# A change to a kernel

A Trainium2 kernel in raw Bass. Each change is traced through the code before it is run; then its result is given, and at the end why.

## The inputs

From the reference program:

~~~python
D_MODEL = 1024
BATCH = 1
SEQ = 256
DEPTH = 2
N_MEM = 256
HEAD_DIM = 64
ROT_DIM = HEAD_DIM // 4
ROPE_THETA = 500000.0
MEM_HEADS = 4
MEM_WIDTH = MEM_HEADS * HEAD_DIM
MIX_WIDTH = D_MODEL
PRIMARY_WIDTH = MIX_WIDTH - MEM_WIDTH
NSA_HEADS = PRIMARY_WIDTH // HEAD_DIM
NSA_KV_GROUPS = 3
NSA_GROUP_SIZE = NSA_HEADS // NSA_KV_GROUPS
NSA_KV_WIDTH = NSA_KV_GROUPS * HEAD_DIM
CMP_BLOCK = 32
CMP_STRIDE = 16
CMP_HIDDEN = 256
SEL_BLOCK = 64
SEL_TOPK = 16
WINDOW = 512
Q_BLOCK = 64
NSA_IN = PRIMARY_WIDTH + 6 * NSA_KV_WIDTH + 3 * NSA_HEADS + MEM_WIDTH
RWKV_HEADS = PRIMARY_WIDTH // HEAD_DIM
DECAY_LORA = 64
AAA_LORA = 64
GATE_LORA = 128
RWKV_SHIFT_W = 3 * PRIMARY_WIDTH + DECAY_LORA + AAA_LORA + GATE_LORA
RWKV_IN = RWKV_SHIFT_W + MEM_WIDTH
RWKV_GN_EPS = HEAD_DIM * 1e-5
FFN_HIDDEN = ((8 * D_MODEL + 3 * 256 - 1) // (3 * 256)) * 256
NORM_EPS = 1e-6
NEG = -1e30
FORCE = 1e6
kernel_name = 'hybrid_nsa_rwkv7_memory_trunk'
~~~

The reference program's inputs, by name, type and shape:

~~~text
x: float32 [1, 256, 1024]
mem: float32 [1, 256, 1024]
positions: int32 [1, 256]
mem_norm_g: float32 [1024]
w_mem_kv: float32 [1024, 512]
pre_mix_g: float32 [2, 1024]
post_mix_g: float32 [2, 1024]
pre_ffn_g: float32 [2, 1024]
post_ffn_g: float32 [2, 1024]
w_out: float32 [2, 1024, 1024]
w_ffn_in: float32 [2, 1024, 5632]
w_ffn_out: float32 [2, 2816, 1024]
nsa_w_in: float32 [1, 1024, 2212]
nsa_gate_b: float32 [1, 36]
nsa_cmp_pos_k: float32 [1, 32, 64]
nsa_cmp_pos_v: float32 [1, 32, 64]
nsa_cmp_k_w1: float32 [1, 2048, 256]
nsa_cmp_k_w2: float32 [1, 256, 64]
nsa_cmp_v_w1: float32 [1, 2048, 256]
nsa_cmp_v_w2: float32 [1, 256, 64]
rwkv_w_in: float32 [1, 1024, 2816]
rwkv_mu: float32 [1, 2560]
rwkv_w0: float32 [1, 768]
rwkv_w2: float32 [1, 64, 768]
rwkv_a0: float32 [1, 768]
rwkv_a2: float32 [1, 64, 768]
rwkv_g2: float32 [1, 128, 768]
rwkv_k_k: float32 [1, 768]
rwkv_k_a: float32 [1, 768]
rwkv_r_k: float32 [1, 12, 64]
rwkv_ln_g: float32 [1, 768]
rwkv_ln_b: float32 [1, 768]
~~~

## The kernel

This version passes the check below. Parts that the changes do not touch are left out, as marked.

~~~python
from contextlib import ExitStack
import numpy as np
import concourse.bass as bass
from concourse import mybir
ALU = mybir.AluOpType
ACT = mybir.ActivationFunctionType
AX = mybir.AxisListType
F32 = mybir.dt.float32
F32R = mybir.dt.float32r
I32 = mybir.dt.int32
P = 128
D = 1024
SEQ = 256
# ... lines 14 to 41 left out
FT = PRIM // P
# ... lines 43 to 59 left out
RAW, SPL = 6, 5
AHEAD = SPL - 3
SLOTS = 3
PIECE = 2048
def weight_pieces(w_mem_kv, nsa_w_in, w1k, w1v, w_out, w_ffn_in, w_ffn_out, rwkv_w_in):
# ... lines 65 to 78 left out
    for layer in range(2):
# ... lines 80 to 87 left out
        for c in range(NFC):
            for part in range(2):
                out.append(kt_view(w_ffn_in[layer])[:, :, FFN * part + FC * c:FFN * part + FC * c + FC])
# ... lines 91 to 96 left out
def trunk(nc, x, mem, positions, mem_norm_g, w_mem_kv, pre_mix_g, post_mix_g, pre_ffn_g, post_ffn_g,
# ... lines 98 to 100 left out
    pieces, first = weight_pieces(w_mem_kv, nsa_w_in[0], nsa_cmp_k_w1[0], nsa_cmp_v_w1[0], w_out,
                                  w_ffn_in, w_ffn_out, rwkv_w_in[0])
    NPIECES = len(pieces)
    with ExitStack() as ctx:
# ... lines 105 to 116 left out
        w_lo = at(base[0], "w_lo", [P, RAW, PIECE], F32R)
        raw = put("w_raw", [P, RAW, PIECE])
        w_hi = put("w_hi", [P, SPL, PIECE], F32R)
# ... lines 120 to 245 left out
        psum = ctx.enter_context(nc.psum_tensor("ps", [P, 8, 512], F32))
        def sem(name):
            return ctx.enter_context(nc.semaphore(name))
        landed = [sem(f"w_landed{i}") for i in range(RAW)]
        hi_done = sem("w_hi_done")
        lo_done = sem("w_lo_done")
        used = sem("w_used")
# ... lines 253 to 276 left out
        a_sc, a_max, a_exp, a_coef, a_p, a_tp, a_ptA, a_ptD, a_pv, a_hi, a_lo = (
            sem("a_sc"), sem("a_max"), sem("a_exp"), sem("a_coef"), sem("a_p"), sem("a_tp"), sem("a_ptA"),
            sem("a_ptD"), sem("a_pv"), sem("a_hi"), sem("a_lo"))
# ... lines 280 to 306 left out
        def raw_view(i):
            src = pieces[i]
            return raw[:, i % RAW, 0:src.shape[1] * src.shape[2]].rearrange("p (k n) -> p k n", k=src.shape[1])
        def size(i):
            src = pieces[i]
            return src.shape[1] * src.shape[2]
        def kt_of(buf, i, k):
            src = pieces[i]
            n = src.shape[2]
            return buf[:, i % (RAW if buf is w_lo else SPL), k * n:(k + 1) * n]
        land_value, count = [], [0] * RAW
        for i in range(NPIECES):
            count[i % RAW] += 16
            land_value.append(count[i % RAW])
# ... lines 321 to 325 left out
        HALVES = [slice(0, D // 2), slice(D // 2, D)]
# ... lines 327 to 330 left out
        def tile(t):
            return slice(t * P, t * P + P)
        def quarter(m, t, k):
            bank = (turn_bank(m, t), acc_bank(m, t))[k // 4] + k // 2 % 2
            return psum[:, bank, k % 2 * P:k % 2 * P + P]
        def up_bank(c, part):
            return 6 - 2 * part if c % 2 else 2 * part
        NORM_COL = [A_MEMG, A_PREMIX, A_PREFFN, A_PREMIX + 8, A_PREFFN + 8]
        def rows(queue, dst, r, src):
            n = int(np.prod(src.shape)) // P
            v = src if len(src.shape) == 1 else src.rearrange("a b -> (a b)")
            queue.dma_start(dst[r:r + n, :], v.rearrange("(r p) -> r p", p=P)).then_inc(in_vec, 16)
        LOADS_A = [(rowsA, A_MEMG, mem_norm_g), (rowsA, A_PREMIX, pre_mix_g), (rowsA, A_PREFFN, pre_ffn_g),
                   (rowsA, A_POSK, nsa_cmp_pos_k[0]), (rowsA, A_POSV, nsa_cmp_pos_v[0])]
        LOADS_B = [(rowsB, B_MU, rwkv_mu[0]), (rowsB, B_W0, rwkv_w0[0]), (rowsB, B_A0, rwkv_a0[0]),
                   (rowsB, B_KK, rwkv_k_k[0]), (rowsB, B_KA, rwkv_k_a[0]), (rowsB, B_RK, rwkv_r_k[0]),
                   (rowsB, B_LNG, rwkv_ln_g[0]), (rowsB, B_LNB, rwkv_ln_b[0])]
        N_VEC = len(LOADS_A) + len(LOADS_B)
        @block.sync
        def _(sp):
            def load_piece(i):
                if i >= RAW:
                    sp.wait_ge(used, i - RAW + 1)
                sp.dma_start(raw_view(i), pieces[i]).then_inc(landed[i % RAW], 16)
            sp.dma_start(hn[:], mem[0].rearrange("(t p) d -> p t d", p=P)).then_inc(in_mem, 16)
            for item in LOADS_B:
                rows(sp, *item)
            load_piece(0)
            load_piece(1)
            sp.dma_start(h[:], x[0].rearrange("(t p) d -> p t d", p=P)).then_inc(in_x, 16)
            for i in range(2, NPIECES):
                load_piece(i)
            for t in range(TT):
                for i, half in enumerate(HALVES):
                    sp.wait_ge(p_h, 2 * TT * 3 + 2 * t + i + 1)
                    sp.dma_start(out[0, t * P:(t + 1) * P, half], h[:, t, half]).then_inc(stored, 16)
            sp.wait_ge(stored, 16 * 2 * TT)
        def rows_of(head):
            return slice(HD * (head % 2), HD * (head % 2) + HD)
        nsa_units = [(f, t, "nsa") for t in range(TT) for f in range(FT)]
        mem_units = [(f, t, "mem") for f in range(FT, KD) for t in range(TT)]
        UNITS = [mem_units + nsa_units, mem_units]
        UBASE = [0, len(nsa_units + mem_units)]
# ... lines 374 to 380 stand in the diff
            PASS_A.append((PASS_A[-1] if u else 0) + (both or u % 2 == 0))
            PASS_D.append((PASS_D[-1] if u else 0) + (both or u % 2 == 1))
        def branches(unit):
            return (2, unit[1] + 1) if unit[2] == "nsa" else (1, TT)
# ... lines 385 to 392 stand in the diff
            return UBASE[layer] + before[-1] + 1 if before else UBASE[layer]
        TURNS = ([("dup", j) for j in range(6)] + [("q", f) for f in range(FT)]
                 + [("dup", j) for j in range(6, 12)] + [("mk", 0), ("mk", 1), ("mq", 0), ("mq", 1)])
        NTURN = len(TURNS) // 2
        PE_STEPS = ["aab", "sq2", "sq4", "r2", "sq8", "r3", "j", "turn", "f", "f2", "w", "t",
                    "aak", "ark", "arb", "v", "b", "k"]
        DVE_STEPS = ["Dt", "Et", "D", "R2", "R3", "J", "W", "T", "Aak", "Ark", "Arb"]
        ACT_STEPS = ["P2", "P4", "P8", "R", "F", "F2", "V", "B", "K"]
        POST_BANK = (2, 3)
        Z_BANK, U_BANK, Y_BANK, S_BANK, YT_BANK = 0, 1, (6, 7), 4, 5
        def step(steps, name):
            return steps.index(name) + 1
        def tok(c):
            return slice(CH * c, CH * c + CH)
        def half(c):
            return c // 2, slice(CH * (c % 2), CH * (c % 2) + CH)
        def six(bank):
            return psum[:, bank, 0:FT * CH].rearrange("p (f n) -> p f n", n=CH)
        def spread(t):
            return t.unsqueeze(1).to_broadcast([P, FT, CH])
        @block.gpsimd
        def _(pool):
            chain = [0]
            def link(ins):
                chain[0] += 1
                ins.then_inc(s_pool, 1)
                pool.wait_ge(s_pool, chain[0])
            link(pool.memset(ident[:], 0.0))
            pool.affine_select(ident[:], ident[:], [[-1, P]], ALU.not_equal, 1.0, base=0,
                               channel_multiplier=1).then_inc(consts, 1)
            pool.memset(cst[:, 0:1], EPS).then_inc(consts, 1)
            pool.memset(cst[:, 1:2], GN_EPS).then_inc(consts, 1)
            link(pool.memset(posi[:], 0))
            pool.dma_start(posi[:, 0:TT], positions[0].rearrange("(t p) -> p t", p=P),
                           allow_slow_non_contiguous=True).then_inc(in_small, 16)
            for g in range(GROUPS):
                pool.dma_start(posi[g * NCMP:(g + 1) * NCMP, TT:TT + 1],
                               positions[:, CMP_BLOCK - 1:SEQ:CMP_STRIDE].rearrange("a n -> n a"),
                               allow_slow_non_contiguous=True).then_inc(in_small, 16)
            pool.dma_start(gateb[:], nsa_gate_b.to_broadcast([P, GATES])).then_inc(in_small, 16)
            for dst, src in ((w2k, nsa_cmp_k_w2), (w2v, nsa_cmp_v_w2)):
                pool.dma_start(dst[:], src[0].rearrange("(k p) n -> p k n", p=P)).then_inc(in_small, 16)
            for i in range(HALF):
# ... lines 436 to 517 left out
            link(pool.tensor_tensor(m[1], m[2], m[0], ALU.subtract))
# ... lines 519 to 539 left out
        def _(pe):
# ... lines 541 to 560 left out
            def tok_strip(m, t, part, i):
                pe.wait_ge(lo_done, i + 1)
                for k in range(KD):
                    if part == 0 and k % 2 == 0:
                        pe.wait_ge(j_lo, 4 * (TT * m + t) + k // 2 + 1)
                    ins = three(psum[:, turn_bank(m, t) + part, 0:FC], xh[:, k, tile(t)], xl[:, k, tile(t)],
                                kt_of(w_hi, i, k), kt_of(w_lo, i, k), start=k == 0, stop=k == KD - 1)
                ins.then_inc(used if t else f_mm, 1)
            def tok_strips(m, i):
                for t in range(TT):
                    if t:
                        norm_tile(m, t)
                    for part in range(2):
                        tok_strip(m, t, part, i + part)
# ... lines 575 to 577 left out
            def token_gemm(g, ah, al, between=None):
                i0 = first["mem"] if g == 0 else first["nsa"] + 2 * (g - 1)
                n = pieces[i0].shape[2]
                for hf in range(2):
                    if hf and between is not None:
                        between()
                    pe.wait_ge(lo_done, i0 + hf + 1)
                    for t in range(TT):
                        if hf == 0 and g >= 2:
                            pe.wait_ge((tok_evA, tok_evD)[t], g - 1)
                        for k in range(4):
# ... lines 589 to 591 left out
                            ins = three(psum[:, 4 + 2 * (g % 2) + t, 0:n], ah[:, kk, t * P:(t + 1) * P],
                                        al[:, kk, t * P:(t + 1) * P], kt_of(w_hi, i0 + hf, k), kt_of(w_lo, i0 + hf, k),
# ... lines 594 to 598 left out
                    ins.then_inc(used, 1)
# ... lines 600 to 610 left out
            def cmp_gemm(kv):
                pe.wait_ge(kp_hi, kv + 1)
                pe.wait_ge(kp_lo, kv + 1)
                for hf in range(2):
                    i = first["cmp"] + 2 * kv + hf
                    pe.wait_ge(lo_done, i + 1)
                    for j in range(CJ // 2):
                        jj = CJ // 2 * hf + j
                        ins = three(psum[0:GROUPS * NCMP, 4 + kv, 0:CMP_HIDDEN], kph[kv][:, jj, :], kpl[kv][:, jj, :],
                                    kt_of(w_hi, i, j), kt_of(w_lo, i, j), start=jj == 0, stop=jj == CJ - 1)
                    ins.then_inc(used, 1)
# ... lines 622 to 730 left out
            def attention(layer):
                n = len(UNITS[layer])
                for s in range(n + LAG_V):
# ... lines 734 to 739 left out
                    if layer == 0 and s == NMEM + LAG_T:
                        pe.wait_ge(b_pt, TT)
                        pe.wait_ge(cmp_set, 2)
                    if 0 <= s - LAG_T < n:
                        probs_turn(layer, s - LAG_T)
                    if layer == 0 and s == 3:
                        block_key_turn()
                    if 0 <= s - LAG_V < n:
                        values(layer, s - LAG_V)
# ... lines 749 to 758 left out
            def full_gemm(i0, order, n, m, ah, al, ready=None, base=0, n_ready=0):
                last = n - 1
                pairs = range(n) if m % 2 else OUT_PAIRS[m // 2]
                for j, t in order:
                    if t == 0:
                        pe.wait_ge(lo_done, i0 + j + 1)
                        if j < n_ready:
                            pe.wait_ge(ready, base + j + 1)
                    for nh in range(2):
                        if (j, t) == (last, 1) and nh and m < 3:
                            norm_tile(m, 0)
                        for k in range(2):
                            kk = 2 * pairs[j] + k
                            c = slice(512 * nh, 512 * nh + 512)
                            ins = three(psum[:, acc_bank(m, t) + nh, :], ah[:, kk, t * P:(t + 1) * P],
                                        al[:, kk, t * P:(t + 1) * P], kt_of(w_hi, i0 + j, k)[:, c],
                                        kt_of(w_lo, i0 + j, k)[:, c], start=j + k == 0,
                                        stop=j == last and k == 1)
                    if t == TT - 1:
                        ins.then_inc(used, 1)
                    elif j == last:
                        ins.then_inc(p_acc, 1)
            def feature_strip(i, bank):
                pe.wait_ge(lo_done, i + 1)
                for j in range(2):
                    c = slice(P * j, P * j + P)
                    for k in range(KD):
                        ins = three(psum[:, bank, j * SEQ:(j + 1) * SEQ], kt_of(w_hi, i, k)[:, c],
                                    kt_of(w_lo, i, k)[:, c], xh[:, k, :], xl[:, k, :], start=k == 0, stop=k == KD - 1)
                ins.then_inc(used, 1)
            def wide_strip(i, bank):
                pe.wait_ge(lo_done, i + 1)
                for j in range(2):
                    c = slice(P * j, P * j + P)
                    for k in range(KD):
                        pe.matmul(psum[:, bank + j, :], kt_of(w_hi, i, k)[:, c], xx[:, k, :, :].rearrange("p c n -> p (c n)"),
                                  start=k == 0, stop=False)
                        ins = pe.matmul(psum[:, bank + j, 0:SEQ], kt_of(w_lo, i, k)[:, c], xh[:, k, :],
                                        start=False, stop=k == KD - 1)
                ins.then_inc(used, 1)
# ... lines 799 to 804 left out
            def ffn(layer):
                w0 = (NFC - 1) * layer
                tok_strips(2 * layer, first["up", layer])
                for c in range(1, NFC):
# ... lines 809 to 812 left out
                    for part in range(2):
                        if c == 1 and part == 1:
                            first_turns(layer)
                        wide_strip(first["up", layer] + 2 * c + part, up_bank(c, part))
# ... lines 817 to 1016 left out
                ins = each(Z_BANK, at1(c, 0), rows64(vT, c), start=True, stop=not c)
                if c:
                    pe.wait_ge(k_ss, c)
                    ins = each(Z_BANK, ar(c, 0), state, start=False, stop=True)
                ins.then_inc(k_z, 1)
                if c >= 2:
                    pe.wait_ge(gn_sub, c - 1)
                each(Y_BANK[c % 2], at1(c, 1), rows64(vT, c), start=True, stop=False)
                if c:
                    each(Y_BANK[c % 2], ar(c, 1), state, start=False, stop=False)
                if c < NCH - 1:
                    A(c, "K")
                    each(S_BANK, rows64(k_T, c), rows64(vT, c), start=True, stop=False)
                    grams(c + 1)
                pe.wait_ge(k_zs, c + 1)
                each(U_BANK, inv(c), z_in).then_inc(k_u, 1)
                if c < NCH - 1:
                    reads_and_v(c + 1)
                pe.wait_ge(k_us, c + 1)
                if c < NCH - 1:
                    each(S_BANK, rows64(aT, c), u_in, start=False, stop=True).then_inc(k_s, 1)
                V(c, "Arb")
                each(Y_BANK[c % 2], at2(c, 0), u_in, start=False, stop=True).then_inc(k_y, 1)
                if c < NCH - 1:
                    keys(c + 1)
                if c == NCH - 1:
                    out_pieces([(0, 0)])
                if c:
                    turn_y(c - 1)
            pe.wait_ge(y_lo, 2)
            out_pieces([(1, 0), (2, 0)])
            turn_y(NCH - 1)
            out_pieces([(3, 0)])
            pe.wait_ge(y_lo, NCH)
            out_pieces([(j, 1) for j in range(N_OUT)])
            ffn(1)
        @block.scalar
        def _(act):
            split = [0]
            def split_to(n):
                for i in range(split[0], min(n, NPIECES)):
                    act.wait_ge(landed[i % RAW], land_value[i])
                    if i >= SPL:
# ... lines 1060 to 1065 stand in the diff
                    act.wait_ge(in_mem, 16)
                elif n == 1:
                    act.wait_ge(in_x, 16)
                    act.wait_ge(n_lo, 4)
                    act.wait_ge(n_tp, 4)
                act.activation(psum[:, 0:2, :], src[:, 0, :].rearrange("p (b n) -> p b n", b=2), ACT.Square,
                               accum_out=ssq[:, 0:1]).then_inc(n_sqA, 1)
                if n == 0:
                    act.wait_ge(consts, 2)
                for t in range(TT):
                    act.wait_ge((n_sqA, n_sqD)[t], n + 1)
                    act.activation(rms[:, t:t + 1], ssq[:, t:t + 1], ACT.Sqrt, bias=cst[:, 0:1], scale=1.0 / D).then_inc(n_rms, 1)
                    if t == 0:
                        act.wait_ge(n_inv, TT * n + 1)
                        act.activation(hn[:, 0, :], src[:, 0, :], ACT.Copy, scale=rin[:, 0:1]).then_inc(n_scA, 1)
                if n == 0:
                    split_to(1)
                    act.wait_ge(vec_ev, 1)
                elif n == 1:
                    split_to(3)
                norm_hi(n)
            def norm_hi(n):
                dh = mh if n == 0 else xh
                for b in range(KD // 2):
                    act.wait_ge(n_tp, 4 * n + b + 1)
                    for j in range(2):
                        k = 2 * b + j
                        ins = act.activation(dh[:, k, :], psum[:, b, j * SEQ:(j + 1) * SEQ], ACT.Copy,
                                             scale=colA[:, NORM_COL[n] + k:NORM_COL[n] + k + 1])
                    ins.then_inc(n_hi, 1)
            def token_out(g):
                act.wait_ge(tok_mm, g + 1)
                dst = mkv[:, 0, :] if g == 0 else pr[:, 0, 512 * (g - 1):min(512 * g, NSA_IN)]
                act.activation(dst, psum[:, 4 + 2 * (g % 2), 0:dst.shape[1]], ACT.Copy).then_inc(tok_evA, 1)
            def turn_out(k):
                act.wait_ge(tp0, k + 1)
                src = psum[:, k % 4, :].rearrange("p (j n) -> p j n", j=2)
                kind, n = TURNS[2 * k]
                if k < 3:
                    act.activation(KC[0:HD, n:n + 2, :], src[0:HD], ACT.Copy)
                    act.activation(KC[HD:P, n:n + 2, 0:SEQ - 1], src[HD:P, :, 1:SEQ], ACT.Copy).then_inc(tp0A, 1)
                else:
                    dst = {"dup": kT, "q": qT, "mq": mqT, "mk": mkT}[kind]
                    n = n - 6 if kind == "dup" else n
                    act.activation(dst[:, n:n + 2, :], src, ACT.Copy).then_inc(tp0A, 1)
# ... lines 1111 to 1123 left out
            def probs_out(layer, i):
# ... lines 1125 to 1131 left out
                    act.wait_ge(a_pv, u - 1)
                if kind == "nsa":
                    act.activation(PT[layer][:, u % 2, 0, 0:nbr * nk, :],
                                   psum[:, 4, 0:nbr * nk * P].rearrange("p (k n) -> p k n", n=P), ACT.Copy).then_inc(a_ptA, 1)
                else:
                    act.activation(PT[layer][:, u % 2, :, 0:nk, :],
                                   psum[:, 4, :].rearrange("p (e k n) -> p e k n", e=2, n=P), ACT.Copy).then_inc(a_ptA, 1)
            def values_hi(layer, i):
                u = UBASE[layer] + i
                f, t, kind = UNITS[layer][i]
                bank, cols = out_cols(UNITS[layer][i])
                act.wait_ge(a_pv, u + 1)
                act.activation(xh[:, f, tile(t)], psum[:, bank, cols], ACT.Copy).then_inc(a_hi, 1)
            def hidden_out():
                act.wait_ge(c_tp, 1)
                act.activation(hcT[:], psum[:, 5, 0:4 * GROUPS * NCMP].rearrange("p (k n) -> p k n", k=4), ACT.Copy).then_inc(c_ev, 1)
            def block_key_out():
                act.wait_ge(c_kt, 1)
                act.activation(kcT[:], psum[:, 5, 256:256 + GROUPS * NCMP], ACT.Copy).then_inc(c_ev, 1)
            def block_exps():
                for t in range(TT):
                    act.wait_ge(b_sub, t + 1)
                    v = sc[:, t, :, 0:NCMP]
                    act.activation(v, v, ACT.Exp, scale=SCALE).then_inc(b_exp, 1)
            def block_probs_out():
                for t in range(TT):
                    act.wait_ge(b_tp, t + 1)
                    act.activation(pcT[:, t], psum[:, 5 + 2 * t, 0:GROUPS * P].rearrange("p (q n) -> p q n", q=GROUPS),
                                   ACT.Copy).then_inc(b_pt, 1)
            def attention(layer):
                n = len(UNITS[layer])
                for s in range(n + LAG_V + 1):
                    if s < n:
                        exps(layer, s)
                    if layer == 0 and s == 1:
                        hidden_out()
                    if 0 <= s - LAG_T < n:
                        probs_out(layer, s - LAG_T)
                    if layer == 0 and s == 3:
                        block_key_out()
                    if layer == 0 and s == 5:
                        block_exps()
                    if layer == 0 and s == 6:
# ... lines 1175 to 1182 stand in the diff
                n = TT * m + t
                if t == 0:
                    act.wait_ge(p_acc, m + 1)
                else:
                    act.wait_ge(used, last_piece)
                a, b = acc_bank(m, t), turn_bank(m, t)
                act.activation(psum[:, b, :], psum[:, a, :], ACT.Square, accum_out=psum2[:, t, 0:1]).then_inc(p_sq, 1)
                act.wait_ge(p_tmp, 2 * n + 1)
                act.activation(psum[:, b + 1, :], psum[:, a + 1, :], ACT.Square, accum_out=psum2[:, t, 1:2]).then_inc(p_sq, 1)
                act.wait_ge(p_sq, 2 * n + 2)
                act.wait_ge(p_bias, n + 1)
                act.activation(post_rms[:, t:t + 1], psum2[:, t, 1:2], ACT.Sqrt, bias=pbias[:, t:t + 1],
                               scale=1.0 / D).then_inc(p_rms, 1)
            def scale(m, t):
                n = TT * m + t
                for i, half in enumerate(HALVES):
                    act.wait_ge(p_h, 2 * n + i + 1)
                    act.activation(psum[:, turn_bank(m, t) + i, :], h[:, t, half], ACT.Square,
                                   accum_out=hsum[:, t, i:i + 1]).then_inc(q_sq, 1)
                act.wait_ge(q_sq, 2 * n + 2)
                act.wait_ge(q_bias, n + 1)
                act.activation(rms[:, t:t + 1], hsum[:, t, 1:2], ACT.Sqrt, bias=hbias[:, t:t + 1],
                               scale=1.0 / D).then_inc(q_rms, 1)
                act.wait_ge(q_inv, n + 1)
                act.activation(hn[:, t, HALVES[1]], h[:, t, HALVES[1]], ACT.Copy, scale=rin[:, t:t + 1]).then_inc(q_scA, 1)
            def tile_hi(m, t):
                n = TT * m + t
                for k in range(KD):
                    if k % 4 == 0:
                        act.wait_ge(j_tp, 2 * n + k // 4 + 1)
                    col = NORM_COL[m + 2] + k
                    ins = act.activation(xh[:, k, tile(t)], quarter(m, t, k), ACT.Copy, scale=colA[:, col:col + 1])
                    if k % 2:
                        ins.then_inc(j_hi, 1)
            def join(m, last_piece):
                for t in range(TT):
                    post(m, t, last_piece)
                    scale(m, t)
                    if t == 0:
                        split_to(last_piece + 2)
                    tile_hi(m, t)
                split_to(last_piece + 5)
            def ffn(layer):
                m, w0 = 2 * layer, (NFC - 1) * layer
                i0 = first["up", layer]
                def hidden_hi(c):
# ... lines 1229 to 1234 left out
                    act.activation(hh[:, 2 * c:2 * c + 2, :], src, ACT.Copy).then_inc(up_hi, 1)
                for t in range(TT):
                    if t == 0:
                        act.wait_ge(f_mm, 2 * m + 1)
                    else:
                        act.wait_ge(used, i0 + 1)
                    act.activation(sg[:, t, :], psum[:, turn_bank(m, t), 0:FC], ACT.Silu).then_inc(c0_silu, 1)
                for c in range(1, NFC):
                    i = i0 + 2 * c
                    split_to(i + 3 + AHEAD)
                    if c > 1:
                        act.wait_ge(up_mul, w0 + c - 1)
                    for part in range(2):
                        act.wait_ge(used, i + 1 + part)
                        bank = up_bank(c, part)
                        act.activation(side[:, part], psum[:, bank:bank + 2, SEQ:2 * SEQ], ACT.Copy).then_inc(up_side, 1)
                        if part == 0:
# ... lines 1252 to 1254 left out
                            split_to(i + 4 + AHEAD)
                hidden_hi(NFC - 1)
                load_sqrt()
                split_to(first["down", layer] + N_DOWN + 2)
# ... lines 1259 to 1261 left out
            split_to(2)
            norm(1)
            split_to(3)
            token_out(0)
            split_to(4)
            act.wait_ge(trig_r, 1)
            act.activation(trig[:], ang[:], ACT.Sin).then_inc(trig_s, 1)
            for g in range(1, 6):
                i = first["nsa"] + 2 * (g - 1)
                split_to(i + 3 + AHEAD)
                if g == 4:
# ... lines 1273 to 1275 left out
                    act.activation(kph[0][:], kpf[:], ACT.Copy).then_inc(kp_hi, 1)
                if g == 5:
                    act.wait_ge(kp_f, 2)
                    act.activation(kph[1][:], kpf[:], ACT.Copy).then_inc(kp_hi, 1)
                    turn_out(4)
                split_to(i + 4 + AHEAD)
# ... lines 1282 to 1285 left out
            split_to(i + 5)
# ... lines 1287 to 1289 left out
            split_to(i + 7)
            for kv in range(2):
                act.wait_ge(used, i + 2 * kv + 2)
# ... lines 1293 to 1297 left out
            split_to(first["out", 0] + N_OUT + 1)
# ... lines 1299 to 1301 left out
            def tok_out(t):
                for q in range(2):
                    if t == 0:
                        act.wait_ge(f_mm, 2 + q + 1)
                    else:
                        act.wait_ge(used, first["rwkv"] + q + 1)
                    act.activation(tm[:, t, q, :], psum[:, turn_bank(1, t) + q, 0:FC], ACT.Copy).then_inc(f_ev, 1)
            def strip_out(q):
                if q < 2:
                    act.wait_ge(f_tp, q + 1)
                else:
                    act.wait_ge(used, first["rwkv"] + q + 1)
                src = psum[:, 6 + q if q < 2 else 4 + q % 2, :].rearrange("p (j n) -> p j n", j=2)
                if q == 10:
                    act.activation(mqT[:], src, ACT.Copy).then_inc(fm_out, 1)
# ... lines 1317 to 1321 left out
                act.activation(shb[q % 2][:, :, 1:SEQ + 1], src, ACT.Copy).then_inc(fm_out, 1)
# ... lines 1323 to 1326 left out
            for q in range(11):
                split_to(first["rwkv"] + q + 3 + AHEAD)
# ... lines 1329 to 1345 left out
                if q == 2:
                    for j in range(FT // 2):
                        act.wait_ge(g_mm, j + 1)
                        act.activation(gT[:, 2 * j:2 * j + 2, :], psum[:, j, :].rearrange("p (j n) -> p j n", j=2), ACT.Copy).then_inc(g_ev, 1)
# ... lines 1350 to 1360 left out
            split_to(first["rwkv"] + 11 + 3 + AHEAD)
# ... lines 1362 to 1369 left out
            for c in range(NCH):
                M(c, "sq2")
                act.activation(x2[:, c].rearrange(flat2), two(c), ACT.Copy).then_inc(pa[c], 1)
            for c in range(NCH):
                M(c, "sq4")
                act.wait_ge(pp[c], 1)
                act.activation(x1[:, c].rearrange(flat2), two(c), ACT.Copy).then_inc(pa[c], 1)
            for c in range(NCH):
                M(c, "sq8")
                act.activation(x2[:, c, 0], six(2 * c + 1), ACT.Copy).then_inc(pa[c], 1)
            for c in range(NCH):
                M(c, "turn")
                act.activation(x1[:, c, 0], six(2 * c), ACT.Copy).then_inc(pa[c], 1)
            for c in range(NCH):
                M(c, "f")
                act.activation(x2[:, c, 1], six(2 * c), ACT.Copy)
                act.activation(x2[:, c, 0], six(2 * c + 1), ACT.Copy).then_inc(pa[c], 1)
            for c in range(NCH):
                M(c, "f2")
                act.activation(x1[:, c, 1], six(2 * c), ACT.Copy).then_inc(pa[c], 1)
            def tok_copy(c, name, dst, i):
                M(c, name)
                act.activation(dst[:, :, tok(c)], six(POST_BANK[i]), ACT.Copy).then_inc(pa[c], 1)
# ... lines 1393 to 1400 left out
                act.activation(v, v, ACT.Sqrt, bias=cst[:, 1:2], scale=1.0 / HD).then_inc(gn_rt, 1)
            def high(c):
                act.wait_ge(y_fin_ok, c + 1)
                act.activation(xh[:, 0:FT, tok(c)], x2[:, 2, 1], ACT.Copy).then_inc(y_hi, 1)
            tok_copy(0, "v", vT, 1)
            tok_copy(0, "b", aT, 0)
            tok_copy(0, "k", k_T, 1)
            for c in range(NCH):
                act.wait_ge(k_z, c + 1)
                act.activation(zt[:], six(Z_BANK), ACT.Copy).then_inc(k_zs, 1)
                if c:
                    gn_square(c - 1)
                act.wait_ge(k_u, c + 1)
                act.activation(x2[:, 0, 1], six(U_BANK), ACT.Copy).then_inc(k_us, 1)
                if c < NCH - 1:
                    tok_copy(c + 1, "v", vT, 1)
                if c:
                    gn_root(c - 1)
                if c < NCH - 2:
                    tok_copy(c + 1, "b", aT, 0)
                    tok_copy(c + 1, "k", k_T, 1)
                if c >= 2:
                    high(c - 2)
            high(NCH - 2)
            gn_square(NCH - 1)
            gn_root(NCH - 1)
            high(NCH - 1)
            split_to(first["out", 1] + N_OUT + 2)
            join(2, first["out", 1] + N_OUT)
            ffn(1)
            for t in range(TT):
                post(3, t, first["down", 1] + N_DOWN)
        @block.vector
        def _(dve):
            chain = [0]
            def link(ins):
                chain[0] += 1
                ins.then_inc(s_dve, 1)
                dve.wait_ge(s_dve, chain[0])
            split = [0]
            def split_to(n):
                for i in range(split[0], min(n, NPIECES)):
                    dve.wait_ge(hi_done, i + 1)
# ... lines 1444 to 1449 stand in the diff
                    dve.wait_ge(in_mem, 16)
                elif n == 1:
                    dve.wait_ge(in_x, 16)
                    dve.wait_ge(n_tp, 4)
                if n:
                    dve.wait_ge(n_lo, 4 * n)
                dve.tensor_tensor_reduce(psum[:, 2:4, :].rearrange("p b n -> p (b n)"), src[:, 1, :], src[:, 1, :], 1.0, 0.0,
                                         ALU.mult, ALU.add, ssq[:, 1:2]).then_inc(n_sqD, 1)
            def norm(n):
                src = hn if n == 0 else h
                norm_start(n)
                for t in range(TT):
                    dve.wait_ge(n_rms, TT * n + t + 1)
                    dve.reciprocal(rin[:, t:t + 1], rms[:, t:t + 1]).then_inc(n_inv, 1)
                dve.wait_ge(n_inv, TT * (n + 1))
                dve.tensor_scalar(hn[:, 1, :], src[:, 1, :], rin[:, 1:2], None, ALU.mult).then_inc(n_scD, 1)
            def norm_lo(n):
                dl, dh = (ml, mh) if n == 0 else (xl, xh)
                for b in range(KD // 2):
                    dve.wait_ge(n_hi, 4 * n + b + 1)
                    for j in range(2):
                        k = 2 * b + j
                        c = NORM_COL[n] + k
                        ins = dve.scalar_tensor_tensor(dl[:, k, :], psum[:, b, j * SEQ:(j + 1) * SEQ], colA[:, c:c + 1],
                                                       dh[:, k, :], ALU.mult, ALU.subtract)
                    ins.then_inc(n_lo, 1)
            def token_out(g):
                i0 = first["mem"] if g == 0 else first["nsa"] + 2 * (g - 1)
                dve.wait_ge(used, i0 + 2)
                dst = mkv[:, 1, :] if g == 0 else pr[:, 1, 512 * (g - 1):min(512 * g, NSA_IN)]
                dve.tensor_copy(dst, psum[:, 5 + 2 * (g % 2), 0:dst.shape[1]]).then_inc(tok_evD, 1)
            def turn_out(k):
                dve.wait_ge(tp0, k + 1)
                src = psum[:, k % 4, :].rearrange("p (j n) -> p j n", j=2)
                kind, n = TURNS[2 * k]
                if k < 3:
                    dve.tensor_copy(KC[0:HD, n:n + 2, :], src[0:HD])
                    dve.tensor_copy(KC[HD:P, n:n + 2, 0:SEQ - 1], src[HD:P, :, 1:SEQ]).then_inc(tp0D, 1)
                else:
                    dst = {"dup": kT, "q": qT, "mq": mqT, "mk": mkT}[kind]
                    n = n - 6 if kind == "dup" else n
                    dve.tensor_copy(dst[:, n:n + 2, :], src).then_inc(tp0D, 1)
            def rope(a, b, cos, sin, tmp, done=None):
# ... lines 1493 to 1496 left out
                dve.tensor_tensor(a, tmp[0], tmp[1], ALU.subtract)
# ... lines 1498 to 1545 left out
                                    psum[:, 5, 0:nbr * nk * P].rearrange("p (k n) -> p k n", n=P)).then_inc(a_ptD, 1)
                else:
                    dve.tensor_copy(PT[layer][:, u % 2, :, 0:nk, :],
                                    psum[:, 4, :].rearrange("p (e k n) -> p e k n", e=2, n=P)).then_inc(a_ptD, 1)
            def values_lo(layer, i):
                u = UBASE[layer] + i
                f, t, kind = UNITS[layer][i]
                bank, cols = out_cols(UNITS[layer][i])
                dve.wait_ge(a_hi, u + 1)
                dve.tensor_tensor(xl[:, f, tile(t)], psum[:, bank, cols], xh[:, f, tile(t)], ALU.subtract).then_inc(a_lo, 1)
            def block_kv_out():
                dve.wait_ge(c_w2, 1)
                n = GROUPS * NCMP
                dve.tensor_copy(vcs[0:NCMP], psum[0:NCMP, 7, HD:HD + KVW].rearrange("p (g d) -> p g d", d=HD)).then_inc(c_kd, 1)
                link(dve.tensor_copy(kcs[:], psum[0:n, 7, 0:HD]))
                rope(kcs[:, 0:HALF], kcs[:, HALF:ROT], trig[0:n, TT, 1, :], trig[0:n, TT, 0, :],
                     [rt[0:n, 8 * k:8 * k + 8] for k in range(4)])
                for c in range(2):
                    ins = dve.tensor_copy(kcd[:, c, :], kcs[:])
                ins.then_inc(c_kd, 1)
            def block_scores_out():
                dve.wait_ge(b_sc, 1)
                dve.wait_ge(cmp_set, 1)
                for t in range(TT):
                    v = sc[:, t, :, 0:NCMP]
                    mask = bcmask[:, t * NCMP:(t + 1) * NCMP].unsqueeze(1).to_broadcast([P, FT, NCMP])
                    for e in range(2):
                        src = psum[:, 5 + 2 * e, FT * NCMP * t:FT * NCMP * (t + 1)].rearrange("p (h n) -> p h n", n=NCMP)
                        ins = dve.tensor_tensor(v.rearrange("p (f e) n -> p e f n", e=2)[:, e], src, mask, ALU.add)
                    link(ins)
                    link(dve.tensor_reduce(cmx[:], v, AX.X, ALU.max))
                    dve.tensor_tensor(v, v, cmx[:].unsqueeze(2).to_broadcast([P, HEADS, NCMP]), ALU.subtract).then_inc(b_sub, 1)
            def block_probs():
                dve.wait_ge(gate_s, 1)
                for t in range(TT):
                    dve.wait_ge(b_exp, t + 1)
                    v = sc[:, t, :, 0:NCMP]
                    link(dve.tensor_reduce(csum[:], v, AX.X, ALU.add))
                    link(dve.tensor_scalar(csum[:], csum[:], 1e-30, None, ALU.max))
                    link(dve.reciprocal(csum[:], csum[:]))
                    link(dve.scalar_tensor_tensor(ccf[:], csum[:], rowok[:, t:t + 1],
                                                  gates[:, t, :].rearrange("p (h g) -> p h g", g=3)[:, :, 0], ALU.mult, ALU.mult))
# ... lines 1588 to 1594 stand in the diff
                        factors(layer, s - 1)
                    if layer == 0 and s == 2:
                        block_kv_out()
                    if layer == 0 and s == 4:
                        block_scores_out()
                    if layer == 0 and s == 5:
# ... lines 1601 to 1610 stand in the diff
                if t == 0:
                    dve.wait_ge(p_acc, m + 1)
                else:
                    dve.wait_ge(used, last_piece)
                a = acc_bank(m, t)
                dve.tensor_tensor(hn[:, t, HALVES[1]], psum[:, a + 1, :], gain[:, HALVES[1]], ALU.mult).then_inc(p_tmp, 1)
                dve.wait_ge(p_sq, 2 * n + 1)
                dve.tensor_tensor(hn[:, t, HALVES[0]], psum[:, a, :], gain[:, HALVES[0]], ALU.mult).then_inc(p_tmp, 1)
                dve.tensor_scalar(pbias[:, t:t + 1], psum2[:, t, 0:1], 1.0 / D, EPS, ALU.mult, ALU.add).then_inc(p_bias, 1)
                dve.wait_ge(p_rms, n + 1)
                dve.wait_ge(p_tmp, 2 * n + 2)
                link(dve.reciprocal(post_rin[:, t:t + 1], post_rms[:, t:t + 1]))
                for half in HALVES:
                    dve.scalar_tensor_tensor(h[:, t, half], hn[:, t, half], post_rin[:, t:t + 1], h[:, t, half],
                                             ALU.mult, ALU.add).then_inc(p_h, 1)
            def scale(m, t):
                n = TT * m + t
                dve.wait_ge(q_sq, 2 * n + 1)
                dve.tensor_scalar(hbias[:, t:t + 1], hsum[:, t, 0:1], 1.0 / D, EPS, ALU.mult, ALU.add).then_inc(q_bias, 1)
                dve.wait_ge(q_rms, n + 1)
                dve.reciprocal(rin[:, t:t + 1], rms[:, t:t + 1]).then_inc(q_inv, 1)
                dve.wait_ge(q_inv, n + 1)
                dve.wait_ge(p_h, 2 * n + 2)
                dve.tensor_scalar(hn[:, t, HALVES[0]], h[:, t, HALVES[0]], rin[:, t:t + 1], None, ALU.mult).then_inc(q_scD, 1)
            def tile_lo(m, t):
                n = TT * m + t
                for k in range(KD):
                    if k % 2 == 0:
                        dve.wait_ge(j_hi, 4 * n + k // 2 + 1)
                    col = NORM_COL[m + 2] + k
                    ins = dve.scalar_tensor_tensor(xl[:, k, tile(t)], quarter(m, t, k), colA[:, col:col + 1],
                                                   xh[:, k, tile(t)], ALU.mult, ALU.subtract)
                    if k % 2:
                        ins.then_inc(j_lo, 1)
            def join(m, last_piece):
                for t in range(TT):
                    post(m, t, last_piece)
                    scale(m, t)
                    if t == 0:
                        split_to(last_piece + 2)
                    tile_lo(m, t)
                split_to(last_piece + 5)
            def ffn(layer):
                m, w0 = 2 * layer, (NFC - 1) * layer
                i0 = first["up", layer]
                def hidden_lo(c):
                    dve.wait_ge(up_hi, NFC * layer + c + 1)
                    src = hid[:] if c else psum[:, 2, :].rearrange("p (j n) -> p j n", j=2)
                    dve.tensor_tensor(hl[:, 2 * c:2 * c + 2, :], src, hh[:, 2 * c:2 * c + 2, :],
                                      ALU.subtract).then_inc(up_lo, 1)
                for t in range(TT):
# ... lines 1662 to 1664 left out
                    else:
                        dve.wait_ge(used, i0 + 2)
                    dve.tensor_tensor(hid[:, t, :], sg[:, t, :], psum[:, turn_bank(m, t) + 1, 0:FC], ALU.mult).then_inc(c0_mul, 1)
                for c in range(1, NFC):
                    i = i0 + 2 * c
                    split_to(i + 3 + AHEAD)
# ... lines 1671 to 1677 left out
                    split_to(i + 4 + AHEAD)
# ... lines 1679 to 1684 left out
                split_to(first["down", layer] + N_DOWN + 2)
# ... lines 1686 to 1690 left out
            split_to(1)
            norm_lo(0)
            split_to(2)
            norm(1)
            split_to(3)
            norm_lo(1)
            token_out(0)
            split_to(4)
# ... lines 1699 to 1709 left out
            for part in TURN:
                link(dve.scalar_tensor_tensor(ang[:], turns[:], -float(part), ang[:], ALU.mult, ALU.add))
# ... lines 1712 to 1731 left out
            def block_inputs_lo(kv):
                dve.wait_ge(kp_hi, kv + 1)
                dve.tensor_tensor(kpl[kv][:], kpf[:], kph[kv][:], ALU.subtract).then_inc(kp_lo, 1)
            small = [rt[:, 48 * k:48 * k + 48].rearrange("p (t h d) -> p t h d", t=TT, d=HALF) for k in range(4)]
            dve.wait_ge(trig_s, 1)
            for g in range(1, 6):
                i = first["nsa"] + 2 * (g - 1)
                split_to(i + 3 + AHEAD)
# ... lines 1740 to 1748 left out
                split_to(i + 4 + AHEAD)
# ... lines 1750 to 1769 left out
            split_to(first["cmp"] + 7)
            attention(0)
            split_to(first["out", 0] + N_OUT + 1)
# ... lines 1773 to 1777 left out
            def shift(q):
# ... lines 1779 to 1782 left out
                link(dve.tensor_tensor(dst[:, j0:j0 + 2, :], shb[q % 2][:, :, 0:SEQ], shb[q % 2][:, :, 1:SEQ + 1], ALU.subtract))
# ... lines 1784 to 1789 left out
            for q in range(10):
                split_to(first["rwkv"] + q + 3 + AHEAD)
                shift(q)
                if q == 1:
# ... lines 1794 to 1801 left out
                    dve.tensor_tensor(v, v, mid[:].rearrange("p f t -> p (f t)").unsqueeze(2).to_broadcast([P, FT * TT, P + 1]),
                                      ALU.subtract).then_inc(cs_ok, 1)
# ... lines 1804 to 1849 left out
            split_to(first["rwkv"] + 11 + 2 + AHEAD)
            attention(1)
            split_to(first["rwkv"] + 11 + 3 + AHEAD)
# ... lines 1853 to 1891 left out
            def gn_mean(c):
# ... lines 1893 to 1898 left out
                dve.tensor_tensor(yc[:, c % 2], y, m.unsqueeze(2).to_broadcast([P, FT, CH]), ALU.subtract).then_inc(gn_sub, 1)
# ... lines 1900 to 1907 left out
            def finish(c):
# ... lines 1909 to 1915 left out
                dve.tensor_tensor(xl[:, 0:FT, tok(c)], yf, xh[:, 0:FT, tok(c)], ALU.subtract).then_inc(y_lo, 1)
# ... lines 1917 to 1936 left out
            split_to(first["out", 1] + N_OUT + 2)
# ... lines 1938 to 1958 left out
~~~

## The check

Each version is built for the chip and then run in the instruction-level simulator with its race detector on. The run must end, and the outputs must be finite and agree with the reference within bounds. A version can fail by a data race, a semaphore race, a deadlock, NaN or inf, wrong values, a read of memory that it has not written, or a refusal by the build. The simulator fills memory that was never written with NaN and refuses most reads of bytes that still belong to an earlier tile.

## Change 1, to the kernel above

~~~diff
--- before.py
+++ after.py
@@ -374,7 +374,7 @@
         N_UNITS = UBASE[1] + len(mem_units)
         NMEM = len(mem_units)
         SC_BANK = ((2, 3), (0, 1))
-        LAG_T, LAG_V = 3, 4
+        LAG_T, LAG_V, HALF_STEPS = 3, 4, 12
         PASS_A, PASS_D = [], []
         for u, unit in enumerate(UNITS[0] + UNITS[1]):
             both = unit[2] == "nsa"
@@ -385,8 +385,7 @@
         def out_cols(unit):
             f, t, kind = unit
             if kind == "mem":
-                c = SEQ * (f - FT) + P * t
-                return 6, slice(c, c + P)
+                return 6 + t, slice(P * (f - FT), P * (f - FT) + P)
             return 6 + f % 2, slice(P * t, P * t + P)
         def out_free(layer, i):
             before = [v for v in range(i) if out_cols(UNITS[layer][v])[0] == out_cols(UNITS[layer][i])[0]]
@@ -1060,6 +1059,15 @@
                         act.wait_ge(used, i - SPL + 1)
                     act.activation(w_hi[:, i % SPL, 0:size(i)], raw[:, i % RAW, 0:size(i)], ACT.Copy).then_inc(hi_done, 1)
                 split[0] = max(split[0], min(n, NPIECES))
+            def split_half(i, part):
+                c = slice(size(i) // 2 * part, size(i) // 2 * (part + 1))
+                if part == 0:
+                    act.wait_ge(landed[i % RAW], land_value[i])
+                    act.wait_ge(used, i - SPL + 1)
+                ins = act.activation(w_hi[:, i % SPL, c], raw[:, i % RAW, c], ACT.Copy)
+                if part:
+                    ins.then_inc(hi_done, 1)
+                    split[0] = i + 1
             def norm(n):
                 src = hn if n == 0 else h
                 if n == 0:
@@ -1175,8 +1183,8 @@
                         block_probs_out()
                     if 0 <= s - LAG_V < n:
                         values_hi(layer, s - LAG_V)
-                    if layer == 0 and s in (12, 14):
-                        split_to(first["out", 0] + (4 if s == 12 else 5))
+                    if layer == 0 and s + 1 - HALF_STEPS in range(4):
+                        split_half(first["out", 0] + 3 + (s + 1 - HALF_STEPS) // 2, (s + 1 - HALF_STEPS) % 2)
             def load_sqrt():
                 act.activation(cst[:, 7:8], cst[:, 0:1], ACT.Sqrt)
             def post(m, t, last_piece):
@@ -1444,6 +1452,13 @@
                     dve.tensor_tensor(w_lo[:, i % RAW, 0:size(i)], raw[:, i % RAW, 0:size(i)], w_hi[:, i % SPL, 0:size(i)],
                                       ALU.subtract).then_inc(lo_done, 1)
                 split[0] = max(split[0], min(n, NPIECES))
+            def split_half(i, part):
+                c = slice(size(i) // 2 * part, size(i) // 2 * (part + 1))
+                dve.wait_ge(hi_done, i + 1)
+                ins = dve.tensor_tensor(w_lo[:, i % RAW, c], raw[:, i % RAW, c], w_hi[:, i % SPL, c], ALU.subtract)
+                if part:
+                    ins.then_inc(lo_done, 1)
+                    split[0] = i + 1
             def norm_start(n):
                 src = hn if n == 0 else h
                 if n == 0:
@@ -1588,7 +1603,7 @@
                     dve.tensor_tensor(v, v, ccf[:].unsqueeze(2).to_broadcast([P, HEADS, NCMP]), ALU.mult).then_inc(b_p, 1)
             def attention(layer):
                 n = len(UNITS[layer])
-                for s in range(n + LAG_V + 1):
+                for s in range(n + LAG_V + 2):
                     if s < n:
                         maxima(layer, s)
                     if 0 <= s - 1 < n:
@@ -1601,10 +1616,10 @@
                         block_probs()
                     if 0 <= s - LAG_T < n:
                         probs_out(layer, s - LAG_T)
-                    if 0 <= s - LAG_V < n:
-                        values_lo(layer, s - LAG_V)
-                    if layer == 0 and s in (12, 14):
-                        split_to(first["out", 0] + (4 if s == 12 else 5))
+                    if 0 <= s - LAG_V - 1 < n:
+                        values_lo(layer, s - LAG_V - 1)
+                    if layer == 0 and s - HALF_STEPS in range(4):
+                        split_half(first["out", 0] + 3 + (s - HALF_STEPS) // 2, (s - HALF_STEPS) % 2)
             def post(m, t, last_piece):
                 n = TT * m + t
                 dve.wait_ge(in_gain, 16 * (m + 1))
~~~

### Trace

1. The diff, hunk by hunk.
- Constants: `HALF_STEPS = 12` is added; `LAG_T, LAG_V` stay 3, 4.
- `out_cols`: mem units move from bank 6, columns `256*(f-FT)+128*t`, to bank `6 + t`, columns `128*(f-FT)`. This touches PSUM banks 6 and 7, and `out_free` through it.
- ACT `split_half`: half copies raw to `w_hi`, with `hi_done` on part 1 only.
- ACT attention: halves replace `split_to` at s = 11..14.
- DVE `split_half`: half subtractions into `w_lo`, with `lo_done` on part 1.
- DVE attention: the range grows by one, `values_lo` moves one step later, halves run at s = 12..15.

2. Units. D is 1024, so there are 8 feature tiles; FT = 6, TT = 2. `mem_units` are u0 = (6,0), u1 = (6,1), u2 = (7,0), u3 = (7,1); `nsa_units` are u4..u15. n is 16 in layer 0 and 4 in layer 1; UBASE = [0, 16].
New places: u0 bank 6 columns 0:128, u1 bank 7 columns 0:128, u2 bank 6 columns 128:256, u3 bank 7 columns 128:256. Before, all four lay in bank 6.

3. Do the split halves keep the piece sequence? The last split before attention is `split_to(i + 7)` on ACT and `split_to(first["cmp"] + 7)` on DVE. `cmp_gemm` uses four pieces (2*kv + hf), and if out follows cmp directly, as the old calls imply, the next unsplit piece is out+3. ACT runs s = 11, 12 for piece out+3 parts 0, 1, and s = 13, 14 for out+4. DVE runs s = 12, 13 and s = 14, 15 for the same pieces. Afterwards `split[0]` is out+5 on both, which is where the old code stood.

4. Are the waits of the halves enough? Piece out+3 waits `used >= out-1` and out+4 waits `used >= out`. Both are met by the cmp pieces, consumed before ACT's calls need them. The landed wait stands in part 0 and covers part 1. DVE waits `hi_done >= i + 1` even for part 0, and only ACT's part 1 raises it. ACT is a strict FIFO queue according to the Trainium skill, so part 0's write lies ahead of the signalled one. Each out piece has 2*1024 = 2048 elements, and the halves are 0:1024 and 1024:2048, with no remainder. On DVE, `lo_done` rises with part 1 in the same way. ACT's part 1 at s = 12 comes before DVE's part 0 needs it, and ACT does not wait for DVE's halves. No cycle appears here.

5. Does the later `values_lo` starve PE? `out_free` takes the previous unit in the same bank. u2 needs u0's `a_lo`; u3 needs u1; u4 (bank 6) needs u2; u5 (bank 7) needs u3; nsa units afterwards need u-2. PE's values(u) is at step u+4, and DVE's values_lo(u-2) is at step u+3. The lag fits. The DVE range n+6 gives s up to 20 = 15+5, so u15 is reached; in layer 1, s goes up to 9, giving unit 3. No unit is lost.

6. Who else holds bank 7 in layer 0 during steps 5 to 8? Printed readers:
- `block_kv_out`, DVE s = 2, reads bank 7.
- `block_scores_out`, DVE s = 4, reads `psum[:, 5 + 2 * e, ...]`, that is banks 5 and 7, up to column 180.
- `block_probs_out`, ACT s = 6, reads `psum[:, 5 + 2 * t, 0:GROUPS * P]`: bank 7 for t = 1, columns 0:384.
The PE guard is `if layer == 0 and s == NMEM + LAG_T: pe.wait_ge(b_pt, TT)`, at s = 7. The old first values write to bank 7 was u5 (f = 1) at PE step 9, behind that guard. The new one is u1 at PE step 5, ahead of it.

7. Is u1's write ordered behind the block scores' read? Mem units are evacuated alternately: `PASS_D` counts odd u, so DVE copies u1's probabilities in `probs_out` at s = 4. That is after `block_scores_out`, whose bank 7 instruction is closed by `link(ins)` for each t. If values(1) waits for `a_ptD`, as it must to use PT (the line is left out), the scores have been read. This part holds.

8. Is u1's output ordered against the turned block probabilities in bank 7? Their PE call is left out, but its ends are printed. It needs `b_p`, raised by DVE's `block_probs()` at s = 5, and must raise `b_tp` for ACT at s = 6. There are two possible orders on PE.
- Turn after values(1): u1 sits in bank 7 columns 0:128. It is read by `values_hi` at ACT s = 5 and by `values_lo` at DVE s = 6, because s - LAG_V - 1 = 1. The turn writes columns 0:384 of the same bank once `b_p` reaches 2, and DVE raises that at s = 5, before it even issues `values_lo` for u1. `b_p` therefore does not imply `a_lo >= 2`.
- Turn before values(1): values(1) writes columns 0:128 at step 5 before ACT has read the turned block at s = 6. `out_free` for u1 is UBASE[0] = 0, and the `b_pt` wait comes only at step 7.

9. Could another PE wait close the first order? values(2) at step 6 is in bank 6 and waits for u0 only, `a_lo >= 1`. The first need for `a_lo >= 2` is values(3) at step 7, behind the `b_pt` guard, and the turn must have been issued before that guard. The score banks are `SC_BANK` 0..3 and depend on exponentials and maxima of earlier units; the probability turn of u3 depends on factors from DVE s = 4. None reaches DVE's values_lo(1) at s = 6. An `a_lo` wait inside the turn would have had no purpose in the old layout, where bank 7 held no mem output, and the diff adds none. The hidden turn function stays unseen, but only a new kind of wait could save it.

10. What would follow? PE would write the same bytes DVE still reads, in the same bank and quadrants. That is unordered access and a possible PSUM bank collision, which per the Trainium skill the hardware does not arbitrate. xl for feature tile 6, tile 1 would also be wrong.

11. Layer 1, briefly. Mem units take banks 6 and 7 with `out_free` = 16, thus after u15's `a_lo`. `strip_out` reads banks 6 and 7 for q < 2, early. Other bank 7 users near `attention(1)` are left out; nothing printed objects.

12. Weighing. The split halves and the lag hold up. The early use of bank 7 by u1, ahead of the `b_pt` guard and overlapping the turned block probabilities, has no printed wait in either PE order. The race detector should report this before wrong values are compared; the forecast is a data race on PSUM bank 7.

Verdict before the run: it fails with a data race (chance of passing: 10 in 100).

### Result

The version failed with a data race.

~~~text
PsumBankConflict: PSUM bank conflict (core 0): PE WRITE(ps) and the earlier Activation READ(ps) both use PSUM bank 7, partitions 0-31, and nothing orders them: the earlier instruction is Activation instruction #92 and engine PE is only synchronized with Activation instructions through #91.
Prior Instruction I-6348 : ACT Activation wait:S[a_pv]>=2 out=[dt.float32r@x_hi_lo_53_set+3200:[[4096, 128], [1, 128]]] in=[dt.float32@ps_set+3584:[[4096, 128], [1, 128]], 0, 1, 0] func=ActivationFunctionType.Copy  update:S[a_hi]++1
Current Instruction I-1231 :  PE Matmult out=[dt.float32@ps_set+3584:[[4096, 128], [1, 128]]] in=[dt.float32@ident_59_set:[[128, 128], [1, 128]], dt.float32@block_scores_88_set+384:[[768, 128], [1, 128]]] start_tensor_calc=True stop_tensor_calc=True is_transpose=True tile_size=(128, 128) tile_position=(0, 0) 
~~~

## Trying a fix

Step 8's first order is the fault: PE I-1231, a transpose of `block_scores`, writes offset 3584 = 7 * 512, while ACT I-6348, `values_hi` of u1 behind `a_pv` >= 2, reads it. Only u3 comes after the `b_pt` guard, so only u3 can keep bank 7.

~~~diff
--- before.py
+++ after.py
@@ -386,5 +386,6 @@
             f, t, kind = unit
             if kind == "mem":
-                return 6 + t, slice(P * (f - FT), P * (f - FT) + P)
+                c = SEQ * (f - FT) + P * t
+                return 6 + (f - FT) * t, slice(c, c + P)
             return 6 + f % 2, slice(P * t, P * t + P)
         def out_free(layer, i):
~~~

Units u0, u1 and u2 now use bank 6; u3 reaches bank 7 at PE step 7, behind `b_pt`. `out_free` makes values(1) and values(2) wait for DVE's previous unit in the same step. That deadlocks only if a left-out PE call which DVE needs stands after `values`; the score call likely stands first. A left-out user of bank 7 near `attention(1)` is the other risk. Both seem small. Chance of passing: 84 in 100.

The patched version passed the check.

The run confirms that bank 7 is free for u3 at PE step 7, and that the same-step waits of values(1) and values(2) do not deadlock; no chip ran it. It cures the fault but gives up half of the bank spread, in layer 1 too, where no fault was shown. "Only u3 comes after the `b_pt` guard" is true of layer 0's mem units alone; u4 to u15 also come after it. The forecast's score-call order was a guess.

## Why change 1 failed

The deciding rule comes from the message and the Trainium skill's PSUM page: two engines that access one bank and quadrant need an ordering between them. Before the change the old column layout protected these lines, because every mem output lay in bank 6 and the first unit output in bank 7 was that of u5, at PE step 9. A run on a chip could go wrong too: the page reports `PSUM_COLLISION` and wrong reads on overlap, and the transpose can also overwrite output that has not been read.

The trace in hindsight. Step 8 decided it, in its first order: transpose after values(1). The result settles that order and the doubt of step 9 about an unseen wait.

Step 5 is false in "gives s up to 20 = 15+5": range(22) ends at 21, and u15 falls at 20. It is also false in "s goes up to 9, giving unit 3": unit 3 falls at 8. Neither loses a unit. Step 11 is false in giving `out_free` = 16 for all mem units of layer 1: under the change it is 16 for the first two, 17 for the third and 18 for the fourth, since each of the last two has an earlier unit in its bank. All of these still lie after u15's `a_lo`.

Step 10 names "the same bytes DVE still reads"; the reported reader is Activation, which step 8 had listed. Its claim that xl "would also be wrong" is shown by no run.

Steps 7, 8 and 9 leaned on left-out PE functions, and step 3 on the piece order. The DVE read in `values_lo` that step 8 found unordered is gone from bank 7 in the patched version, where u1 is in bank 6.

To carry over. When an output moves to another PSUM bank, list every other access to that bank in the same steps, and check that any two accesses by different engines to the same quadrants are ordered, directly or through a chain of waits; a guard placed for the bank's former first user may come too late.
